# A change to a kernel

A Trainium2 kernel in raw Bass. Each change is traced through the code before it is run; then its result is given, and at the end why.

## The inputs

From the reference program:

~~~python
D_MODEL = 1024
BATCH = 1
SEQ = 128
DEPTH = 2
DEC_BATCH = 1
DEC_SEQ = 256
PAST_LEN = 128
GRID_W = 64
EPS = 1e-6
SSD_HEADS = 16
SSD_HEAD_DIM = 64
D_INNER = SSD_HEADS * SSD_HEAD_DIM
SSD_GROUPS = 2
HEADS_PER_GROUP = SSD_HEADS // SSD_GROUPS
SSD_STATE = 128
SSD_CONV = 3
SSD_CHUNK = 128
CONV_CH = D_INNER + 2 * SSD_GROUPS * SSD_STATE
MLA_HEADS = 16
Q_LORA = 384
KV_LORA = 256
QK_NOPE = 64
ROPE_DIM = 32
V_DIM = 64
ROPE_THETA = 10000.0
Q_BLOCK = 128
ATTN_SCALE = (QK_NOPE + ROPE_DIM) ** -0.5
FFT_GROUPS = 4
FFT_GROUP_W = 256
FFT_W = FFT_GROUPS * FFT_GROUP_W
D_FF = 2816
FFN_CONV = 3
N_BRANCH = 3
OFF_XBC = D_INNER
OFF_DT = OFF_XBC + CONV_CH
OFF_QD = OFF_DT + 2 * SSD_HEADS
OFF_KVD = OFF_QD + Q_LORA
OFF_FFT = OFF_KVD + KV_LORA + ROPE_DIM
IN_COLS = OFF_FFT + FFT_W
kernel_name = "hybrid_ssd_mla_fnet_diffusion_step"
~~~

The reference program's inputs, by name, type and shape:

~~~text
x_prompt: float32 [1, 128, 1024]
x_sample: float32 [1, 256, 1024]
cache_ckv: float32 [1, 2, 128, 256]
cache_kpe: float32 [1, 2, 128, 32]
state_ssm: float32 [1, 2, 2, 16, 64, 128]
c: float32 [1, 1024]
c_ctx: float32 [1024]
w_ada: float32 [2, 1024, 6144]
b_ada: float32 [2, 6144]
g_pre_mix: float32 [2, 1024]
g_post_mix: float32 [2, 1024]
g_pre_ffn: float32 [2, 1024]
g_post_ffn: float32 [2, 1024]
w_in: float32 [2, 1024, 4288]
w_gate: float32 [2, 1024, 3072]
b_gate: float32 [2, 3072]
w_o: float32 [2, 1024, 1024]
conv_ssd_w: float32 [2, 3, 1536]
conv_ssd_b: float32 [2, 1536]
dt_bias: float32 [2, 2, 16]
a_log: float32 [2, 2, 16]
d_skip: float32 [2, 16]
g_ssd_norm: float32 [2, 1024]
w_ssd_out: float32 [2, 1024, 1024]
g_q_norm: float32 [2, 384]
w_q_up: float32 [2, 384, 1536]
g_kv_norm: float32 [2, 256]
w_kv_up: float32 [2, 256, 2048]
w_mla_out: float32 [2, 1024, 1024]
w_fft_out: float32 [2, 1024, 1024]
w_up: float32 [2, 1024, 5632]
conv_ffn_w: float32 [2, 3, 5632]
conv_ffn_b: float32 [2, 5632]
w_down: float32 [2, 2816, 1024]
~~~

## The kernel

This version passes the check below. Parts that the changes do not touch are left out, as marked.

~~~python
from contextlib import ExitStack
import numpy as np
import concourse.bass as bass
from concourse import mybir
F32 = mybir.dt.float32
F32R = mybir.dt.float32r
BF16 = mybir.dt.bfloat16
ALU = mybir.AluOpType
ACT = mybir.ActivationFunctionType
AX = mybir.AxisListType
P = 128
LAYERS = 2
CTX, LAT, PAST = 128, 256, 128
T = CTX + LAT
KEYS = T + PAST
D = 1024
DB = D // P
# ... lines 18 to 22 left out
QL, KVL = 384, 256
QB, KVB = QL // P, KVL // P
XBC_B = 12
FF_B = 22
FF_H = FF_B // 2
# ... lines 28 to 31 left out
SEGS = ((0, CTX), (CTX, T))
CHUNKS = T // P
PROB = 3 * LAT + CTX
RING = 4
AHEAD = 2
STAGES = {}
TILES = 0
# ... lines 39 to 41 left out
    STAGES[_name] = (TILES, _count)
# ... lines 43 to 57 left out
for _name, _count in (("ident", 128), ("tri", 256), ("ones", 128), ("rope", T), ("dft_ch", 2 * 512),
# ... lines 59 to 62 left out
N_DFT = N_CONSTS - N_KEPT
class Signal:
    def __init__(self, sem, per_layer):
# ... lines 66 to 72 stand in the diff
    ctx = ExitStack()
    with ctx:
        def sb(name, shape, dt=F32):
# ... lines 76 to 78 left out
        def signal(name, per_layer):
            return Signal(sem(name), per_layer)
# ... lines 81 to 89 left out
        coef = sb("coef", [P, 6, DB, 2])
        h_hi = sb("h_hi", [P, DB, T], F32R)
        h_lo = sb("h_lo", [P, DB, T], F32R)
        in_hi = sb("in_hi", [P, DB * T + KVB * KEYS + QB * T], F32R)
        in_lo = sb("in_lo", [P, DB * T + KVB * KEYS + QB * T], F32R)
        y_hi, y_lo = (v[:, 0:FF_H * T].rearrange("p (k n) -> p k n", k=FF_H) for v in (in_hi, in_lo))
        kvq_hi, kvq_lo = (v[:, DB * T:] for v in (in_hi, in_lo))
        wide = sb("wide", [P, DB, T])
        mix = sb("mix", [P, DB, T])
        root = sb("root", [P, T])
        rstd = sb("rstd", [P, T])
# ... lines 101 to 104 left out
        low = mix[:, 0:KVB + QB, :]
# ... lines 106 to 148 left out
        ps = ctx.enter_context(nc.psum_tensor("ps", [P, 8, 512], F32))
# ... lines 150 to 157 left out
        ones = const("ones")
# ... lines 159 to 165 left out
        q_hi = kvq_hi[:, KVB * KEYS:].rearrange("p (k n) -> p k n", k=QB)
        q_lo = kvq_lo[:, KVB * KEYS:].rearrange("p (k n) -> p k n", k=QB)
# ... lines 168 to 172 left out
        used = signal("used", TILES)
        taken = signal("taken", TILES)
# ... lines 175 to 181 stand in the diff
        side_used = signal("side_used", SIDE)
# ... lines 183 to 189 stand in the diff
        kvq_hi_made = signal("kvq_hi_made", 5)
        kvq_lo_made = signal("kvq_lo_made", 5)
        y_value = signal("y_value", 2 * DB)
        y_hi_made = signal("y_hi_made", 4 * DB + FF_B)
        y_lo_made = signal("y_lo_made", 4 * DB + FF_B)
# ... lines 195 to 243 left out
        ch_made = signal("ch_made", CHUNKS * GROUPS)
        ch_taken = signal("ch_taken", CHUNKS * GROUPS)
# ... lines 246 to 254 stand in the diff
        mixed = signal("mixed", 1 + 2 * DB)
        dve_chain = signal("dve_chain", DVE_LINKS)
        act_chain = signal("act_chain", ACT_LINKS)
        def through(eng, stage, body):
            t, count = STAGES[stage]
            first, end = t, t + count
            while t % RING and t < end:
                body(t, t // RING, t % RING, t - first)
                t += 1
            turns = (end - t) // RING
            if turns > 1:
                with eng.Fori(0, turns) as r:
                    for j in range(RING):
                        body(r * RING + (t + j), r + t // RING, j, r * RING + (t + j - first))
                t += turns * RING
            while t < end:
                body(t, t // RING, t % RING, t - first)
# ... lines 272 to 277 stand in the diff
            settle(dve, dve_marks)
            return dve.engine_nop()
        def spread(ap, n):
            return ap.unsqueeze(2).broadcast_to([ap.shape[0], ap.shape[1], n])
        def repeat(ap, n):
            return ap.unsqueeze(1).broadcast_to([ap.shape[0], n, ap.shape[1]])
        def ssd(pe, L):
            for c in range(CHUNKS):
# ... lines 286 to 288 left out
                if c == 1:
                    pe.wait_ge(rows_out.sem, rows_out.at(L, 5))
# ... lines 291 to 306 left out
            pe.matmul(ps[:, 3, 96:192], ones, dts[:, 1, :], start=True, stop=True).then_inc(acum_sums.sem, 1)
# ... lines 308 to 337 left out
            def rows(u):
                c, g, d = UNITS[u]
                if u >= 2:
                    pe.wait_ge(decay_ready.sem, decay_ready.at(L, u - 1))
                for h in range(HALF):
                    bank = ps[:, 4 + 2 * (u % 2) + h // 4, :]
                    if h % 4 == 0:
                        pe.matmul(bank, ident_bf[:, :], repeat(far_bf[:, d, :], 4), start=True, stop=False)
                    at = c * 32 + d * 16 + g * HALF + h
                    for i in range(3):
                        m = pe.matmul(bank[:, h % 4 * P:(h % 4 + 1) * P],
                                      dta_parts[:, i, at:at + 1].broadcast_to([P, P]), tri_bf[:, d, :],
                                      start=False, stop=(h % 4 == 3 and i == 2))
                m.then_inc(rows_made.sem, 1)
# ... lines 352 to 367 left out
        def attention(pe, L, half, product, weights, tile_in):
            t0 = STAGES[f"heads{half}"][0]
            for i in range(4):
# ... lines 371 to 377 left out
                m.then_inc(used.sem, 1)
            for i in range(2):
# ... lines 380 to 384 left out
                m.then_inc(used.sem, 1)
            for i in range(2):
                t = t0 + 6 + i
                tile_in(L, t)
                for s in range(KEYS // P):
                    cols = slice(s * P, (s + 1) * P)
                    parts = []
# ... lines 392 to 395 left out
                m.then_inc(used.sem, 1)
# ... lines 397 to 447 left out
        def fourier(pe, L):
# ... lines 449 to 459 left out
            for b in range(DB):
                g, w = b // 2, (b % 2) * P
                if b >= 4:
                    pe.wait_ge(y_lo_made.sem, y_lo_made.at(L, 2 * DB + b - 3))
# ... lines 464 to 474 left out
        def up_stage(eng, half, body):
            t, count = STAGES[f"up{half}"]
            first, end = t, t + count
# ... lines 478 to 505 left out
        def lagged(eng, first, count, body):
            for t in range(first, first + RING):
                body(t, t // RING, t % RING, t - first)
            sub_stage(eng, first + RING, count - RING, lambda t, turn, j, k: body(t, turn, j, k + RING))
# ... lines 510 to 513 left out
        def gates(L, act, refill, stage, branch):
            def body(t, turn, j, k, i, is_gate):
                refill(L, t, turn, j)
                if is_gate:
                    act.wait_ge(taken.sem, taken.at(L, t + AHEAD))
                    act.activation(gate[:, :], ps[:, 2 * (j % 2), 0:T], ACT.Sigmoid,
                                   bias=param_at("b_gate", i + branch * DB, 1, 0)).then_inc(gate_made.sem, 1)
            pairs(act, stage, body)
        def pairs(eng, stage, body):
            t, count = STAGES[stage]
            first, end = t, t + count
# ... lines 525 to 536 left out
        def ssd_act(L, act, link):
# ... lines 538 to 552 left out
            for u, (c, g, d) in enumerate(UNITS):
# ... lines 554 to 558 left out
                for h in range(HALF):
                    at = c * 32 + d * 16 + g * HALF + h
                    m = act.activation(decay[:, u % 2 * HALF + h, :],
                                       ps[:, 4 + 2 * (u % 2) + h // 4, h % 4 * P:(h % 4 + 1) * P], ACT.Exp,
                                       bias=dts[:, 3, at:at + 1])
                m.then_inc(decay_ready.sem, 1)
        def attention_act(L, act, refill, half):
# ... lines 566 to 589 left out
            def max_row(h):
                act.wait_ge(max_turned.sem, max_turned.at(L, base + h + 1))
                act.activation(q_t[96:97, h, :], ps[96:97, 6, 0:T], ACT.Copy, scale=-1.0).then_inc(max_in.sem, 1)
# ... lines 593 to 606 left out
        def o_hi(L, b):
            nc.scalar.wait_ge(o_ready.sem, o_ready.at(L, 2 * b + 2))
            nc.scalar.activation(y_hi[:, b, :], wide[:, b, :], ACT.Copy).then_inc(y_hi_made.sem, 1)
        def y_los(L, n, value):
            dve = nc.vector
            for k in range(DB):
                dve.wait_ge(y_hi_made.sem, y_hi_made.at(L, n * DB + k + 1))
                dve.tensor_tensor(y_lo[:, k, :], value(k), y_hi[:, k, :].bitcast(F32), ALU.subtract)\
                   .then_inc(y_lo_made.sem, 1)
        def merge(L, stage, branch):
            dve = nc.vector
            def body(t, turn, j, k, i, is_gate):
# ... lines 619 to 621 left out
                if is_gate:
                    dve.wait_ge(gate_made.sem, gate_made.at(L, i + branch * DB + 1))
                    after(dve).then_inc(taken.sem, 1)
                    return
                dve.wait_ge(used.sem, used.at(L, t + 1))
                bank = ps[:, 2 * (j % 2), 0:T]
                if branch == 0:
                    dve.tensor_tensor(mix[:, i, :], gate[:, :], bank, ALU.mult).then_inc(taken.sem, 1)
                else:
                    dve.wait_ge(mixed.sem, mixed.at(L, i + (1 + (branch - 1) * DB)))
                    dve.tensor_tensor(gated[:, :], gate[:, :], bank, ALU.mult).then_inc(taken.sem, 1)
                    dve.wait_ge(taken.sem, taken.at(L, t + 1 + AHEAD))
                    dve.tensor_tensor(mix[:, i, :], mix[:, i, :], gated[:, :], ALU.add).then_inc(mixed.sem, 1)
            pairs(dve, stage, body)
            if branch == 0:
                after(dve).then_inc(mixed.sem, 1)
        def ssd_dve(L, dve, link):
# ... lines 639 to 732 left out
            for u, (c, g, d) in enumerate(UNITS):
                dve.wait_ge(decay_ready.sem, decay_ready.at(L, u + 1))
                buf = decay[:, u % 2 * HALF:(u % 2 + 1) * HALF, :]
                dve.tensor_tensor(buf, buf, repeat(cb[:, 2 * c + g, :], HALF), ALU.mult).then_inc(weighted.sem, 1)
# ... lines 737 to 743 left out
        def attention_dve(L, dve, link, split, tick_taken, half):
            t0 = STAGES[f"heads{half}"][0]
            for i in range(4):
# ... lines 747 to 755 left out
                dve.tensor_tensor(q_t[64:96, 2 * i:2 * i + 2, :], ps[64:96, b:b + 2, 0:T], repeat(rope[64:96, :], 2),
                                  ALU.mult).then_inc(q_rot.sem, 1)
                dve.wait_ge(q_rot.sem, q_rot.at(L, n + 2))
                tick_taken()
                dve.tensor_tensor(q_t[64:96, 2 * i:2 * i + 2, :], q_t[64:96, 2 * i:2 * i + 2, :], rot[64:96, :, :],
                                  ALU.add).then_inc(q_rot.sem, 1)
# ... lines 762 to 773 left out
            def o_lo(b):
                dve.wait_ge(y_hi_made.sem, y_hi_made.at(L, DB + b + 1))
                dve.tensor_tensor(y_lo[:, b, :], wide[:, b, :], y_hi[:, b, :].bitcast(F32), ALU.subtract)\
                   .then_inc(y_lo_made.sem, 1)
# ... lines 778 to 783 left out
            def normalise(h):
                dve.wait_ge(o_made.sem, o_made.at(L, base + h + 1))
                bank = ps[:, 4 + h % 2, 0:T]
# ... lines 787 to 808 left out
        def _(sp):
# ... lines 810 to 820 left out
        def _(pool):
# ... lines 822 to 824 left out
            def side_load(L, g):
                if g == 4:
                    pool.wait_ge(h_lo_made.sem, h_lo_made.at(L, DB))
# ... lines 828 to 841 left out
            with pool.Fori(0, LAYERS) as L:
# ... lines 843 to 858 left out
                pool.dma_start(o_ckv[L], ckv[:, :, 0:CTX]).then_inc(stored, 16)
# ... lines 860 to 871 left out
                settle(pool, pool_marks)
                pool.memset(v_tok[:, :, :, 1, :], 1.0).then_inc(kpe_spread.sem, 1)
                pool.wait_ge(kpe_spread.sem, kpe_spread.at(L, 2))
                settle(pool, pool_marks)
                pool.tensor_copy(k_t[64:96, :, :], repeat(kpe[64:96, :], HALF)).then_inc(kpe_spread.sem, 1)
                pool.wait_ge(o_made.sem, o_made.at(L, HEADS))
                settle(pool, pool_marks)
# ... lines 879 to 885 stand in the diff
            for j in range(AHEAD):
                pool.wait_ge(arrived[j].sem, 16 * (LAYERS * TURNS + 1))
        @block.tensor
        def _(pe):
            def product(out, blocks, first=True, last=True):
                for i, (ah, al, bh, bl) in enumerate(blocks):
                    start, stop = first and i == 0, last and i == len(blocks) - 1
                    pe.matmul(out, ah, bh, start=start, stop=False)
                    pe.matmul(out, ah, bl, start=False, stop=False)
                    m = pe.matmul(out, al, bh, start=False, stop=stop)
                return m
            def weights(j, k, n=P, at=None):
                lo = k * P if at is None else at
                return w_hi[:, j % AHEAD, lo:lo + n], w_lo[:, j % AHEAD, lo:lo + n]
            def tile_in(L, t):
                pe.wait_ge(lo_made.sem, lo_made.at(L, t + 1))
# ... lines 902 to 924 stand in the diff
                pe.wait_ge(side_in[g % 2].sem, side_in[g % 2].at(L, SIDE_ARRIVED[g]))
                for i in range(SIDE_TILES):
                    if g in (4, 5):
                        tile = side_three[g][:, i * 1024:(i + 1) * 1024] if i < 3 else side_last
                    else:
                        tile = side_slot[g % 2][:, i, :]
                    for kk in range(DB):
                        m = pe.matmul(ps[0:8, 5 + g % 2, 0:P], cond_pad[:, kk, 6 - 2 * i:14 - 2 * i],
                                      tile[:, kk * P:(kk + 1) * P], start=(i == 0 and kk == 0),
                                      stop=(i == SIDE_TILES - 1 and kk == DB - 1))
                m.then_inc(side_used.sem, 1)
            def columns(L, v):
                pe.wait_ge(rows_out.sem, rows_out.at(L, 2 * v + 2))
                if v:
                    pe.wait_ge(cols_taken.sem, cols_taken.at(L, v))
                for p in range(2):
                    m = pe.matmul(ps[:, 4, 8 * p:8 * p + 8], mod_rows[:, p, :], ident[0:8, 0:8], start=True, stop=True)
                m.then_inc(cols_made.sem, 1)
            pe.wait_ge(loaded, 48)
            pe.wait_ge(cond_ready, 2)
            pe.wait_ge(side_used.sem, 2)
# ... lines 946 to 1002 stand in the diff
                        pe.wait_ge(y_lo_made.sem, y_lo_made.at(L, 4 * DB + half * FF_H + 1 + k))
                        for b in range(DB):
                            wh, wl = weights(j, b)
                            m = product(ps[:, b, 0:T], [(wh, wl, y_hi[:, k, :], y_lo[:, k, :])],
                                        first=(k == 0), last=(k == FF_H - 1))
                        m.then_inc(used.sem, 1)
                    t0 = STAGES[f"down{half}"][0]
                    for k in range(FF_H):
# ... lines 1011 to 1018 stand in the diff
            def link(L, ins):
                steps[0] += 1
                ins.then_inc(act_chain.sem, 1)
                act.wait_ge(act_chain.sem, act_chain.at(L, steps[0]))
            def refill(L, t, turn, j):
                act.wait_ge(used.sem, used.at(L, t + 1))
                nxt = (j + AHEAD) % RING
                act.wait_ge(arrived[nxt].sem, arrived[nxt].at(L, 16 * (turn + (j + AHEAD) // RING + 1)))
                act.activation(w_hi[:, j % AHEAD, :], raw[:, nxt, :], ACT.Copy).then_inc(hi_made.sem, 1)
            def idle(L, stage):
                through(act, stage, lambda t, turn, j, k: refill(L, t, turn, j))
            def rows(L, g):
                act.wait_ge(side_used.sem, side_used.at(L, g + 3))
# ... lines 1032 to 1043 stand in the diff
            act.activation(cond_pad[:, :, 6:8], cond[:, :, :], ACT.Silu).then_inc(cond_ready, 1)
            for t in range(AHEAD):
                act.wait_ge(arrived[t].sem, 16)
# ... lines 1047 to 1058 stand in the diff
                       .then_inc(conv_mid.sem, 1)
                def xbc_silu(j, k):
                    act.wait_ge(conv_done.sem, conv_done.at(L, k + 1))
                    act.activation(xbc[:, k, :], conv[:, j % 2, :], ACT.Silu).then_inc(silu_done.sem, 1)
                def proj(t, turn, j, k):
                    refill(L, t, turn, j)
                    if not (isinstance(k, int) and k < 2):
# ... lines 1066 to 1069 left out
                t0 = STAGES["proj"][0]
                lagged(act, t0, XBC_B, proj)
                for k in range(XBC_B, 18):
                    t = t0 + k
                    refill(L, t, t // RING, t % RING)
                    if k == XBC_B:
                        xbc_silu(k - 1, k - 1)
                        bank = ps[:, 2 * (t % 2), :]
# ... lines 1078 to 1089 stand in the diff
                ssd_act(L, act, link)
# ... lines 1091 to 1104 stand in the diff
                def f_tile(t, turn, j, k):
                    refill(L, t, turn, j)
                    act.activation(wide[:, k, :], ps[:, 2 * (j % 2), 0:T], ACT.Copy).then_inc(f_ready.sem, 1)
                through(act, "f", f_tile)
                for i in range(CHUNKS * GROUPS):
                    act.wait_ge(ch_made.sem, ch_made.at(L, i + 1))
                    act.activation(f_ch[:, i // GROUPS, i % GROUPS, :], ps[:, 4 + i % 4, :], ACT.Copy)\
                       .then_inc(ch_taken.sem, 1)
                for b in range(DB):
# ... lines 1114 to 1137 stand in the diff
                        if a:
                            act.wait_ge(conv_done.sem, conv_done.at(L, k + (XBC_B + base + 1)))
                            act.activation(gate[:, :], conv[:, j % 2, :], ACT.Silu).then_inc(silu_done.sem, 1)
                        else:
                            act.wait_ge(ag_value.sem, ag_value.at(L, i + (half * FF_H + 1)))
                            act.activation(y_hi[:, i, :], gated[:, :], ACT.Copy).then_inc(y_hi_made.sem, 1)
                    def up(t, turn, j, k, a, i, half=half, base=base):
                        refill(L, t, turn, j)
                        first = isinstance(k, int)
                        if a and not (first and k < 2):
                            act.wait_ge(silu_done.sem, silu_done.at(L, i + (XBC_B + DB + half * FF_H)))
                        if not a and not (first and k < 2):
                            act.wait_ge(ag_value.sem, ag_value.at(L, i + half * FF_H))
                        centre(L, j, "ffn_w", "ffn_b", k + base)
                        if not (first and k == 0):
# ... lines 1153 to 1168 stand in the diff
            steps = [0]
            def link(L, ins):
                steps[0] += 1
                ins.then_inc(dve_chain.sem, 1)
                dve.wait_ge(dve_chain.sem, dve_chain.at(L, steps[0]))
# ... lines 1174 to 1177 left out
            def lo_part(out, value, hi):
                return dve.tensor_tensor(out, value, hi.bitcast(F32), ALU.subtract)
            def tick_taken():
                after(dve).then_inc(taken.sem, 1)
# ... lines 1182 to 1196 stand in the diff
                out = coef[:, 3 * which + (1, 0, 2)[kind], :, :]
                m = dve.tensor_tensor(out if kind == 0 else mod[:, :, :],
                                      ps[:, 4, 0:16].rearrange("p (k s) -> p k s", s=2),
                                      spread(param("b_ada", v * DB, DB), 2), ALU.add)
                m.then_inc(cols_taken.sem, 1)
                dve.wait_ge(cols_taken.sem, cols_taken.at(L, v + 1))
                if kind == 1:
                    link(L, dve.scalar_tensor_tensor(
                        out=out, in0=mod[:, :, :], scalar=1.0,
                        in1=spread(param(("g_pre_mix", "g_pre_ffn")[which], 0, DB), 2), op0=ALU.add, op1=ALU.mult))
                elif kind == 2:
# ... lines 1208 to 1220 stand in the diff
                for lo, hi in SEGS:
                    m = dve.scalar_tensor_tensor(out=buf[:, lo + 1:hi], in0=bank[:, lo:hi - 1],
                                                 scalar=param_at(w_name, k, 3, 0), in1=buf[:, lo + 1:hi],
                                                 op0=ALU.mult, op1=ALU.add)
                m.then_inc(conv_left.sem, 1)
                dve.wait_ge(conv_left.sem, conv_left.at(L, n + 1))
                for lo, hi in SEGS:
                    m = dve.scalar_tensor_tensor(out=buf[:, lo:hi - 1], in0=bank[:, lo + 1:hi],
# ... lines 1229 to 1237 left out
            for d in range(2):
                dve.tensor_copy(tri_bf[:, d, :], tri[d])
                dve.tensor_scalar(far_bf[:, d, :], tri[d], 1.0, 1e30, ALU.subtract, ALU.mult)
# ... lines 1241 to 1244 left out
                   .then_inc(lo_made.sem, 1)
            for _ in range(AHEAD):
# ... lines 1247 to 1259 stand in the diff
                    taps(L, k, j, "conv_w", k, None)
                t0 = STAGES["proj"][0]
# ... lines 1262 to 1266 left out
                bank = ps[:, 2 * (j % 2), :]
                dve.tensor_tensor(gated[64:96, :], bank[32:64, 0:T], rope[32:64, :], ALU.mult).then_inc(kpe_ready.sem, 1)
                dve.tensor_tensor(kpe[64:96, 0:T], bank[64:96, 0:T], rope[64:96, :], ALU.mult).then_inc(kpe_ready.sem, 1)
                dve.wait_ge(kpe_ready.sem, kpe_ready.at(L, 2))
                tick_taken()
                dve.tensor_tensor(kpe[64:96, 0:T], kpe[64:96, 0:T], gated[64:96, :], ALU.add).then_inc(kpe_ready.sem, 1)
                for k in range(KVB + QB):
# ... lines 1274 to 1276 left out
                    dve.wait_ge(used.sem, used.at(L, t + 1))
                    dve.tensor_copy(low[:, k, :], ps[:, 2 * (j % 2), 0:T]).then_inc(taken.sem, 1)
# ... lines 1279 to 1282 left out
                after(dve).then_inc(ckv_ready.sem, 1)
                for k in range(KVB):
                    after(dve).then_inc(kvq_value.sem, 1)
# ... lines 1286 to 1289 left out
                for k in range(QB):
                    dve.scalar_tensor_tensor(out=low[:, KVB + k, :], in0=low[:, KVB + k, :], scalar=param("g_q", k),
                                             in1=rstd[:, :], op0=ALU.mult, op1=ALU.mult).then_inc(kvq_value.sem, 1)
                for k in range(QB):
                    dve.wait_ge(kvq_hi_made.sem, kvq_hi_made.at(L, KVB + k + 1))
                    lo_part(q_lo[:, k, :], low[:, KVB + k, :], q_hi[:, k, :]).then_inc(kvq_lo_made.sem, 1)
                ssd_dve(L, dve, link)
                def z_tile(t, turn, j, k):
                    split(L, t, turn, j)
                    dve.wait_ge(silu_done.sem, silu_done.at(L, XBC_B + k + 1))
                    dve.tensor_tensor(wide[:, k, :], wide[:, k, :], conv[:, j % 2, :], ALU.mult).then_inc(y_value.sem, 1)
# ... lines 1301 to 1303 left out
                for k in range(DB):
                    dve.scalar_tensor_tensor(out=wide[:, k, :], in0=wide[:, k, :], scalar=param("g_ssd", k),
                                             in1=rstd[:, :], op0=ALU.mult, op1=ALU.mult).then_inc(y_value.sem, 1)
# ... lines 1307 to 1312 left out
                through(dve, "f", lambda t, turn, j, k: (split(L, t, turn, j),
# ... lines 1314 to 1316 left out
                merge(L, "out_fft", 2)
                y_los(L, 3, lambda k: mix[:, k, :])
                through(dve, "w_o", lambda t, turn, j, k: (split(L, t, turn, j),
                                                          dve.wait_ge(wo_ready.sem, wo_ready.at(L, k + 1)),
# ... lines 1321 to 1331 stand in the diff
                        dve.wait_ge(y_hi_made.sem, y_hi_made.at(L, i + (4 * DB + half * FF_H + 1)))
                        lo_part(y_lo[:, i, :], gated[:, :], y_hi[:, i, :]).then_inc(y_lo_made.sem, 1)
                    def up(t, turn, j, k, a, i, half=half):
                        split(L, t, turn, j)
                        taps(L, k + (XBC_B + half * FF_B), j, "ffn_w", k + half * FF_B, None)
                        if a:
                            if not (isinstance(i, int) and i == 0):
                                ag_lo(i - 1)
                        else:
                            if not (isinstance(i, int) and i == 0):
                                dve.wait_ge(y_lo_made.sem, y_lo_made.at(L, i + (4 * DB + half * FF_H)))
                            dve.wait_ge(silu_done.sem, silu_done.at(L, i + (XBC_B + DB + half * FF_H + 1)))
                            dve.tensor_tensor(gated[:, :], gate[:, :], conv[:, j % 2, :], ALU.mult)\
# ... lines 1345 to 1366 stand in the diff
    i = np.arange(n)
    angle = 2 * np.pi * ((i[:, None] * i[None, :]) % n) / n
    return np.cos(angle) * scale, np.sin(angle) * scale
# ... lines 1370 to 1374 left out
def constant_tables():
    out = np.zeros((P, N_CONSTS), np.float32)
    def put(name, value):
        at, n = CONSTS[name]
# ... lines 1379 to 1395 left out
    _, sign = rope_swap()
# ... lines 1397 to 1402 left out
def pack_weights(w):
    tiles = np.zeros((LAYERS * TILES, P, 1024), np.float32)
    swap, _ = rope_swap()
# ... lines 1406 to 1413 left out
        def cols(matrix, at, n=P):
# ... lines 1415 to 1433 left out
        for half in range(2):
# ... lines 1435 to 1451 left out
def pack_params(w):
    out = np.zeros((LAYERS, P, N_PARAMS), np.float32)
    def put(name, value):
        at, n = PARAMS[name]
        out[:, :, at:at + n] = value.transpose(1, 0, 2)
    def columns(v):
        return v.reshape(LAYERS, -1, P).transpose(2, 0, 1)
# ... lines 1459 to 1507 left out
~~~

## The check

Each version is built for the chip and then run in the instruction-level simulator with its race detector on. The run must end, and the outputs must be finite and agree with the reference within bounds. A version can fail by a data race, a semaphore race, a deadlock, NaN or inf, wrong values, a read of memory that it has not written, or a refusal by the build. The simulator fills memory that was never written with NaN and refuses most reads of bytes that still belong to an earlier tile.

## Change 1, to the kernel above

~~~diff
--- before.py
+++ after.py
@@ -66,7 +66,9 @@
         self.sem, self.per_layer = sem, per_layer
     def at(self, layer, n):
         return layer * self.per_layer + n
-DVE_LINKS = 61
+NORM_BLOCKS = (DB, KVB, QB, DB, DB, DB, DB)
+DOWN_ORDER = (7, 0, 1, 2, 3, 4, 5, 6)
+DVE_LINKS = 57
 ACT_LINKS = 0
 def build_program(nc, a_x, a_cond, a_state, a_ckv, a_kpe, a_params, a_consts, a_weights, a_ada,
                   o_x, o_ckv, o_kpe, o_state):
@@ -175,7 +177,7 @@
         ready = sem("ready")
         cond_ready = sem("cond_ready")
         pool_marks, pe_marks, dve_marks = sem("pool_marks"), sem("pe_marks"), sem("dve_marks")
-        squares = signal("squares", 7)
+        squares = signal("squares", sum(NORM_BLOCKS))
         sums = signal("sums", 7)
         roots = signal("roots", 7)
         side_in = [Signal(sem(f"side_in{i}"), 112) for i in range(2)]
@@ -183,7 +185,10 @@
         rows_out = signal("rows_out", SIDE)
         cols_made = signal("cols_made", SIDE // 2)
         cols_taken = signal("cols_taken", SIDE // 2)
+        cols_used = signal("cols_used", 2)
+        scaled_by = signal("scaled_by", 4 * DB)
         h_value = signal("h_value", 2 * DB)
+        h_latent = signal("h_latent", 2 * DB)
         h_hi_made = signal("h_hi_made", 2 * DB)
         h_lo_made = signal("h_lo_made", 2 * DB)
         kvq_value = signal("kvq_value", 5)
@@ -246,9 +251,10 @@
         pos_made = signal("pos_made", DB)
         wo_ready = signal("wo_ready", DB)
         down_made = signal("down_made", 2)
-        down_taken = signal("down_taken", 2)
-        x_ready = signal("x_ready", 1)
-        x_mid = signal("x_mid", 1)
+        down_taken = signal("down_taken", 1 + DB)
+        down_taken_act = signal("down_taken_act", 1)
+        x_ready = signal("x_ready", DB)
+        x_mid = signal("x_mid", DB)
         dt_abs = signal("dt_abs", 1)
         dt_exp = signal("dt_exp", 2)
         to_end = signal("to_end", 1)
@@ -272,6 +278,12 @@
                 t += 1
         def at_tile(slot, name="raw"):
             return raw[:, slot % RING, :]
+        def anew(eng, L):
+            number = eng.alloc_register()
+            eng.reg_mov(number, L)
+            return eng.snap(number, min_val=0, max_val=LAYERS - 1)
+        def squares_at(L, n, i):
+            return squares.at(L, sum(NORM_BLOCKS[:n - 1]) + i)
         def settle(eng, mark):
             eng.sem_inc(mark, 1)
         def after(dve):
@@ -879,7 +891,7 @@
                 pool.dma_start(dft, a_consts[:, N_KEPT:]).then_inc(dft_in.sem, 16)
                 for g in range(6, SIDE):
                     side_load(L, g)
-            pool.wait_ge(x_ready.sem, LAYERS * x_ready.per_layer)
+            pool.wait_ge(x_ready.sem, x_ready.at(LAYERS, DB))
             pool.dma_start(o_x, x[:, :, :]).then_inc(stored, 16)
             pool.wait_ge(stored, 16 * (2 * LAYERS + 1))
             pool.wait_ge(state_out.sem, LAYERS * 32)
@@ -902,23 +914,34 @@
                 pe.wait_ge(taken.sem, taken.at(L, t + 1))
             def bank(j):
                 return 2 * (j % AHEAD)
-            def project(L, stage, hi, lo, n=T):
+            def tile_product(t, j, hi, lo, parts=None):
+                for kk in range(DB):
+                    if parts:
+                        pe.wait_ge(parts[0].sem, parts[1] + kk)
+                    m = product(ps[:, bank(j), 0:T], [(*weights(j, kk), hi[:, kk, :], lo[:, kk, :])],
+                                first=(kk == 0), last=(kk == DB - 1))
+                m.then_inc(used.sem, 1)
+            def project(L, stage, hi, lo, parts=None, behind=None):
                 def body(t, turn, j, k):
                     tile_in(L, t)
-                    product(ps[:, bank(j), 0:n], [(*weights(j, kk), hi[:, kk, 0:n], lo[:, kk, 0:n])
-                                                  for kk in range(DB)]).then_inc(used.sem, 1)
+                    tile_product(t, j, hi, lo, parts if isinstance(k, int) and k == 0 else None)
+                    if behind:
+                        behind(k)
                 through(pe, stage, body)
-            def norm_sum(L, n, blocks, sq):
-                pe.wait_ge(squares.sem, squares.at(L, n))
-                for kk in range(blocks):
-                    m = pe.matmul(ps[:, 7, 0:T], ones, sq[:, kk, :], start=(kk == 0), stop=(kk == blocks - 1))
-                m.then_inc(sums.sem, 1)
-            def out_project(L, stage):
+            def norm_sum(L, n, sq, order=None, only=None):
+                blocks = NORM_BLOCKS[n - 1]
+                order = order or range(blocks)
+                for i in range(blocks) if only is None else only:
+                    pe.wait_ge(squares.sem, squares_at(L, n, i + 1))
+                    m = pe.matmul(ps[:, 7, 0:T], ones, sq[:, order[i], :], start=(i == 0), stop=(i == blocks - 1))
+                    if i == blocks - 1:
+                        m.then_inc(sums.sem, 1)
+            def out_project(L, stage, branch):
                 def body(t, turn, j, k):
                     tile_in(L, t)
-                    hi, lo = (h_hi, h_lo) if j % 2 == 0 else (y_hi, y_lo)
-                    product(ps[:, bank(j), 0:T], [(*weights(j, kk), hi[:, kk, :], lo[:, kk, :])
-                                                  for kk in range(DB)]).then_inc(used.sem, 1)
+                    first = isinstance(k, int) and k == 1
+                    tile_product(t, j, *((h_hi, h_lo) if j % 2 == 0 else (y_hi, y_lo)),
+                                 (y_lo_made, y_lo_made.at(L, branch * DB + 1)) if first else None)
                 assert STAGES[stage][0] % 2 == 0
                 through(pe, stage, body)
             def side(L, g):
@@ -946,57 +969,49 @@
             with pe.Fori(0, LAYERS) as L:
                 side(L, 0)
                 side(L, 1)
-                norm_sum(L, 1, DB, wide)
+                norm_sum(L, 1, wide)
                 columns(L, 0)
                 side(L, 2)
                 side(L, 3)
                 columns(L, 1)
-                pe.wait_ge(h_lo_made.sem, h_lo_made.at(L, DB))
-                settle(pe, pe_marks)
-                project(L, "proj", h_hi, h_lo)
-                norm_sum(L, 2, KVB, mix[:, KVB + QB:, :])
+                project(L, "proj", h_hi, h_lo, (h_lo_made, h_lo_made.at(L, 1)))
+                norm_sum(L, 2, mix[:, KVB + QB:, :])
                 side(L, 4)
-                norm_sum(L, 3, QB, mix[:, KVB + QB:, :])
+                norm_sum(L, 3, mix[:, KVB + QB:, :])
                 ssd(pe, L)
                 pe.wait_ge(y_added.sem, y_added.at(L, 2 * CHUNKS - 1))
-                project(L, "z", h_hi, h_lo)
-                norm_sum(L, 4, DB, mix)
+                project(L, "z", h_hi, h_lo,
+                        behind=lambda k: norm_sum(L, 4, mix, only=(k - 2,)) if k >= 2 else None)
+                norm_sum(L, 4, mix, only=(DB - 2, DB - 1))
                 side(L, 5)
-                pe.wait_ge(y_lo_made.sem, y_lo_made.at(L, DB))
-                out_project(L, "out_ssd")
+                out_project(L, "out_ssd", 0)
                 columns(L, 2)
                 pe.wait_ge(cols_taken.sem, cols_taken.at(L, 3))
                 attention(pe, L, 0, product, weights, tile_in)
                 attention(pe, L, 1, product, weights, tile_in)
-                pe.wait_ge(y_lo_made.sem, y_lo_made.at(L, 2 * DB))
-                out_project(L, "out_mla")
+                out_project(L, "out_mla", 1)
                 project(L, "f", h_hi, h_lo)
                 fourier(pe, L)
-                pe.wait_ge(y_lo_made.sem, y_lo_made.at(L, 3 * DB))
-                out_project(L, "out_fft")
+                out_project(L, "out_fft", 2)
                 side(L, 6)
-                pe.wait_ge(y_lo_made.sem, y_lo_made.at(L, 4 * DB))
-                project(L, "w_o", y_hi, y_lo)
-                norm_sum(L, 5, DB, mix)
+                project(L, "w_o", y_hi, y_lo, (y_lo_made, y_lo_made.at(L, 3 * DB + 1)),
+                        behind=lambda k: norm_sum(L, 5, mix, only=(k - 1,)) if k else None)
+                norm_sum(L, 5, mix, only=(DB - 1,))
                 side(L, 7)
                 columns(L, 3)
                 side(L, 8)
-                norm_sum(L, 6, DB, mix)
+                norm_sum(L, 6, mix)
                 side(L, 9)
                 columns(L, 4)
-                pe.wait_ge(h_lo_made.sem, h_lo_made.at(L, 2 * DB))
                 for half in range(2):
                     if half:
                         pe.wait_ge(down_taken.sem, down_taken.at(L, 1))
-                        side(L, 11)
-                    project(L, f"up{half}", h_hi, h_lo)
+                        pe.wait_ge(down_taken_act.sem, down_taken_act.at(L, 1))
+                    project(L, f"up{half}", h_hi, h_lo, None if half else (h_lo_made, h_lo_made.at(L, DB + 1)))
+                    side(L, 10 + half)
+                    pe.wait_ge(rows_out.sem, rows_out.at(L, 11 + half))
                     if half == 0:
-                        side(L, 10)
                         pe.wait_ge(cols_taken.sem, cols_taken.at(L, 5))
-                        pe.wait_ge(rows_out.sem, rows_out.at(L, 11))
-                    else:
-                        columns(L, 5)
-                        pe.wait_ge(cols_taken.sem, cols_taken.at(L, 6))
                     pe.wait_ge(taken.sem, taken.at(L, STAGES[f"down{half}"][0] + AHEAD))
                     def down(t, turn, j, k, half=half):
                         pe.wait_ge(lo_made.sem, lo_made.at(L, t + 1))
@@ -1011,8 +1026,8 @@
                         down(t0 + k, (t0 + k) // RING, (t0 + k) % RING, k)
                     m = pe.matmul(ps[0:1, 7, 510:511], ones[:, 0:1], ones[:, 0:1], start=True, stop=True)
                     m.then_inc(down_made.sem, 1)
-                pe.wait_ge(down_taken.sem, down_taken.at(L, 2))
-                norm_sum(L, 7, DB, mix)
+                norm_sum(L, 7, mix, DOWN_ORDER)
+                columns(L, 5)
         @block.scalar
         def _(act):
             steps = [0]
@@ -1032,12 +1047,28 @@
                 if g >= 2:
                     act.wait_ge(cols_made.sem, cols_made.at(L, g // 2))
                 act.activation(mod_rows[:, g % 2, :], ps[0:8, 5 + g % 2, 0:P], ACT.Copy).then_inc(rows_out.sem, 1)
-            def norm(L, n, src, width, sq, groups=()):
+            def square(sq, src):
                 act.activation(sq, src, ACT.Square).then_inc(squares.sem, 1)
-                for g in groups:
-                    rows(L, g)
+            def norm(L, n, width):
                 act.wait_ge(sums.sem, sums.at(L, n))
-                act.activation(root[:, :], ps[:, 7, 0:T], ACT.Sqrt, scale=1.0 / width, bias=eps[:, 0:1]).then_inc(roots.sem, 1)
+                act.activation(root[:, :], ps[:, 7, 0:T], ACT.Sqrt, scale=1.0 / width, bias=eps[:, 0:1])\
+                   .then_inc(roots.sem, 1)
+            def modulate(L, which):
+                def hi(k):
+                    n = which * DB + k + 1
+                    act.wait_ge(h_value.sem, h_value.at(L, n))
+                    act.wait_ge(h_latent.sem, h_latent.at(L, n))
+                    act.activation(h_hi[:, k, :], wide[:, k, :], ACT.Copy).then_inc(h_hi_made.sem, 1)
+                for k in range(DB):
+                    act.wait_ge(scaled_by.sem, scaled_by.at(L, 2 * which * DB + k + 1))
+                    if k == 0:
+                        act.wait_ge(cols_used.sem, cols_used.at(L, which + 1))
+                    act.activation(wide[:, k, CTX:T], wide[:, k, CTX:T], ACT.Identity,
+                                   scale=coef[:, 3 * which, k, 1:2], bias=coef[:, 3 * which + 1, k, 1:2])\
+                       .then_inc(h_latent.sem, 1)
+                    if k:
+                        hi(k - 1)
+                hi(DB - 1)
             eps = stat[:, 63:64]
             act.wait_ge(loaded, 48)
             act.wait_ge(ready, 1)
@@ -1047,12 +1078,15 @@
                 act.activation(w_hi[:, t, :], raw[:, t, :], ACT.Copy).then_inc(hi_made.sem, 1)
             with act.Fori(0, LAYERS) as L:
                 act.wait_ge(params_in.sem, params_in.at(L, 16))
-                norm(L, 1, x[:, :, :], D, wide[:, :, :], (0, 1))
+                for k in range(DB):
+                    act.wait_ge(x_ready.sem, x_ready.at(L, k + 1))
+                    square(wide[:, k, :], x[:, k, :])
+                rows(L, 0)
+                rows(L, 1)
+                norm(L, 1, D)
                 rows(L, 2)
                 rows(L, 3)
-                for k in range(DB):
-                    act.wait_ge(h_value.sem, h_value.at(L, k + 1))
-                    act.activation(h_hi[:, k, :], wide[:, k, :], ACT.Copy).then_inc(h_hi_made.sem, 1)
+                modulate(L, 0)
                 def centre(L, j, w_name, b_name, k):
                     act.activation(conv[:, j % 2, :], ps[:, 2 * (j % 2), 0:T], ACT.Identity,
                                    scale=param_at(w_name, k, 3, 1), bias=param_at(b_name, k, 1, 0))\
@@ -1078,12 +1112,17 @@
                         act.activation(dt_t[:, :], bank[0:32, 0:T], ACT.Copy)
                         act.activation(kpe_raw[64:96, :], bank[64:96, 0:CTX], ACT.Copy).then_inc(misc_copied.sem, 1)
                 act.wait_ge(taken.sem, taken.at(L, t0 + 18 + AHEAD))
-                norm(L, 2, low[:, 0:KVB, :], KVL, mix[:, KVB + QB:KVB + QB + KVB, :])
+                for k in range(KVB):
+                    square(mix[:, KVB + QB + k, :], low[:, k, :])
+                norm(L, 2, KVL)
                 act.wait_ge(kvq_value.sem, kvq_value.at(L, 2))
                 act.wait_ge(cache_in.sem, cache_in.at(L, 32))
                 for k in range(KVB):
                     act.activation(ckv_hi[:, k, :], ckv[:, k, :], ACT.Copy).then_inc(kvq_hi_made.sem, 1)
-                norm(L, 3, low[:, KVB:, :], QL, mix[:, KVB + QB:, :], (4,))
+                for k in range(QB):
+                    square(mix[:, KVB + QB + k, :], low[:, KVB + k, :])
+                rows(L, 4)
+                norm(L, 3, QL)
                 act.wait_ge(kvq_value.sem, kvq_value.at(L, 5))
                 for k in range(QB):
                     act.activation(q_hi[:, k, :], low[:, KVB + k, :], ACT.Copy).then_inc(kvq_hi_made.sem, 1)
@@ -1091,14 +1130,20 @@
                 def z_tile(t, turn, j, k):
                     refill(L, t, turn, j)
                     act.activation(conv[:, j % 2, :], ps[:, 2 * (j % 2), 0:T], ACT.Silu).then_inc(silu_done.sem, 1)
+                    if k:
+                        z_square(k - 1)
+                def z_square(k):
+                    act.wait_ge(y_value.sem, y_value.at(L, k + 1))
+                    square(mix[:, k, :], wide[:, k, :])
                 through(act, "z", z_tile)
-                act.wait_ge(y_value.sem, y_value.at(L, DB))
-                norm(L, 4, wide[:, :, :], D, mix[:, :, :])
-                act.wait_ge(y_value.sem, y_value.at(L, 2 * DB))
+                z_square(DB - 1)
+                norm(L, 4, D)
                 for k in range(DB):
+                    act.wait_ge(y_value.sem, y_value.at(L, DB + k + 1))
                     act.activation(y_hi[:, k, :], wide[:, k, :], ACT.Copy).then_inc(y_hi_made.sem, 1)
                 rows(L, 5)
                 gates(L, act, refill, "out_ssd", 0)
+                L = anew(act, L)
                 attention_act(L, act, refill, 0)
                 attention_act(L, act, refill, 1)
                 gates(L, act, refill, "out_mla", 1)
@@ -1114,24 +1159,29 @@
                     act.wait_ge(pos_made.sem, pos_made.at(L, b + 1))
                     act.activation(y_hi[:, b, :], ps[:, 4 + b % 4, 0:T], ACT.Copy).then_inc(y_hi_made.sem, 1)
                 gates(L, act, refill, "out_fft", 2)
-                act.wait_ge(mixed.sem, mixed.at(L, 1 + 2 * DB))
                 for k in range(DB):
+                    act.wait_ge(mixed.sem, mixed.at(L, 1 + DB + k + 1))
+                    if k == 0:
+                        act.wait_ge(used.sem, used.at(L, STAGES["w_o"][0]))
                     act.activation(y_hi[:, k, :], mix[:, k, :], ACT.Copy).then_inc(y_hi_made.sem, 1)
                 rows(L, 6)
                 def wo_tile(t, turn, j, k):
                     refill(L, t, turn, j)
+                    if k == 0:
+                        act.wait_ge(y_lo_made.sem, y_lo_made.at(L, 4 * DB))
+                    square(mix[:, k, :], ps[:, 2 * (j % 2), 0:T])
                     act.activation(wide[:, k, :], ps[:, 2 * (j % 2), 0:T], ACT.Copy).then_inc(wo_ready.sem, 1)
                 through(act, "w_o", wo_tile)
-                act.wait_ge(wo_ready.sem, wo_ready.at(L, DB))
-                act.wait_ge(y_lo_made.sem, y_lo_made.at(L, 4 * DB))
-                norm(L, 5, wide[:, :, :], D, mix[:, :, :])
+                L = anew(act, L)
+                norm(L, 5, D)
                 rows(L, 7)
-                act.wait_ge(x_mid.sem, x_mid.at(L, 1))
-                norm(L, 6, x[:, :, :], D, mix[:, :, :], (8,))
+                for k in range(DB):
+                    act.wait_ge(x_mid.sem, x_mid.at(L, k + 1))
+                    square(mix[:, k, :], x[:, k, :])
+                rows(L, 8)
+                norm(L, 6, D)
                 rows(L, 9)
-                for k in range(DB):
-                    act.wait_ge(h_value.sem, h_value.at(L, DB + k + 1))
-                    act.activation(h_hi[:, k, :], wide[:, k, :], ACT.Copy).then_inc(h_hi_made.sem, 1)
+                modulate(L, 1)
                 for half in range(2):
                     base = half * FF_B
                     def finish(j, k, a, i, half=half, base=base):
@@ -1153,16 +1203,17 @@
                             finish(j + 1, k - 1, not a, i if not a else i - 1)
                     up_stage(act, half, up)
                     finish(STAGES[f"up{half}"][0] + FF_B - 1, FF_B - 1, False, FF_H - 1)
-                    if half == 0:
-                        rows(L, 10)
+                    rows(L, 10 + half)
                     t0 = STAGES[f"down{half}"][0]
                     for k in range(FF_H):
                         refill(L, t0 + k, (t0 + k) // RING, (t0 + k) % RING)
                     if half == 0:
-                        rows(L, 11)
-                act.wait_ge(down_taken.sem, down_taken.at(L, 2))
-                norm(L, 7, wide[:, :, :], D, mix[:, :, :])
-                act.wait_ge(x_ready.sem, x_ready.at(L, 1))
+                        act.wait_ge(down_made.sem, down_made.at(L, 1))
+                        act.activation(wide[:, 4:8, :], ps[:, 4:8, 0:T], ACT.Copy).then_inc(down_taken_act.sem, 1)
+                for i, b in enumerate(DOWN_ORDER):
+                    act.wait_ge(down_taken.sem, down_taken.at(L, i + 2))
+                    square(mix[:, b, :], wide[:, b, :])
+                norm(L, 7, D)
             assert steps[0] == ACT_LINKS, steps
         @block.vector
         def _(dve):
@@ -1182,15 +1233,23 @@
             def norm(L, n):
                 dve.wait_ge(roots.sem, roots.at(L, n))
                 link(L, dve.reciprocal(rstd[:, :], root[:, :]))
+            def times_rstd(n, k, src):
+                dve.tensor_tensor(wide[:, k, :], src[:, k, :], rstd[:, :], ALU.mult).then_inc(scaled_by.sem, 1)
             def modulate(L, which):
-                for k in range(DB):
-                    for s, (lo, hi) in enumerate(SEGS):
-                        m = dve.tensor_scalar(wide[:, k, lo:hi], wide[:, k, lo:hi], coef[:, 3 * which, k, s:s + 1],
-                                              coef[:, 3 * which + 1, k, s:s + 1], ALU.mult, ALU.add)
-                    m.then_inc(h_value.sem, 1)
-                for k in range(DB):
+                def lo(k):
                     dve.wait_ge(h_hi_made.sem, h_hi_made.at(L, which * DB + k + 1))
                     lo_part(h_lo[:, k, :], wide[:, k, :], h_hi[:, k, :]).then_inc(h_lo_made.sem, 1)
+                times_rstd(L, 0, x)
+                for k in range(DB):
+                    if k + 1 < DB:
+                        times_rstd(L, k + 1, x)
+                    dve.wait_ge(scaled_by.sem, scaled_by.at(L, 2 * which * DB + k + 1))
+                    dve.tensor_scalar(wide[:, k, 0:CTX], wide[:, k, 0:CTX], coef[:, 3 * which, k, 0:1],
+                                      coef[:, 3 * which + 1, k, 0:1], ALU.mult, ALU.add).then_inc(h_value.sem, 1)
+                    if k >= 2:
+                        lo(k - 2)
+                lo(DB - 2)
+                lo(DB - 1)
             def vector(L, v):
                 which, kind = v // 3, v % 3
                 dve.wait_ge(cols_made.sem, cols_made.at(L, v + 1))
@@ -1208,13 +1267,16 @@
                     link(L, dve.tensor_tensor(out, mod[:, :, :],
                                               spread(param(("g_post_mix", "g_post_ffn")[which], 0, DB), 2), ALU.mult))
             def residual(L, which, signal_):
-                link(L, dve.tensor_tensor(wide[:, :, :], wide[:, :, :], repeat(rstd[:, :], DB), ALU.mult))
+                times_rstd(L, 0, wide)
                 for k in range(DB):
+                    if k + 1 < DB:
+                        times_rstd(L, k + 1, wide)
+                    dve.wait_ge(scaled_by.sem, scaled_by.at(L, (2 * which + 1) * DB + k + 1))
                     for s, (lo, hi) in enumerate(SEGS):
                         m = dve.scalar_tensor_tensor(out=x[:, k, lo:hi], in0=wide[:, k, lo:hi],
                                                      scalar=coef[:, 3 * which + 2, k, s:s + 1], in1=x[:, k, lo:hi],
                                                      op0=ALU.mult, op1=ALU.add)
-                m.then_inc(signal_.sem, 1)
+                    m.then_inc(signal_.sem, 1)
             def taps(L, n, j, w_name, k, last):
                 dve.wait_ge(conv_mid.sem, conv_mid.at(L, n + 1))
                 bank, buf = ps[:, 2 * (j % 2), :], conv[:, j % 2, :]
@@ -1247,13 +1309,15 @@
                 tick_taken()
                 after(dve).then_inc(side_used.sem, 1)
             after(dve).then_inc(caches_free.sem, 1)
+            for _ in range(DB):
+                after(dve).then_inc(x_ready.sem, 1)
             with dve.Fori(0, LAYERS) as L:
                 dve.wait_ge(params_in.sem, params_in.at(L, 16))
                 settle(dve, dve_marks)
                 norm(L, 1)
-                link(L, dve.tensor_tensor(wide[:, :, :], x[:, :, :], repeat(rstd[:, :], DB), ALU.mult))
                 vector(L, 0)
                 vector(L, 1)
+                after(dve).then_inc(cols_used.sem, 1)
                 modulate(L, 0)
                 def conv_tile(t, turn, j, k):
                     split(L, t, turn, j)
@@ -1321,11 +1385,11 @@
                                                           tick_taken()))
                 norm(L, 5)
                 residual(L, 0, x_mid)
-                dve.wait_ge(x_mid.sem, x_mid.at(L, 1))
+                dve.wait_ge(x_mid.sem, x_mid.at(L, DB))
                 vector(L, 3)
                 norm(L, 6)
-                link(L, dve.tensor_tensor(wide[:, :, :], x[:, :, :], repeat(rstd[:, :], DB), ALU.mult))
                 vector(L, 4)
+                after(dve).then_inc(cols_used.sem, 1)
                 modulate(L, 1)
                 for half in range(2):
                     def ag_lo(i, half=half):
@@ -1345,22 +1409,24 @@
                                .then_inc(ag_value.sem, 1)
                     up_stage(dve, half, up)
                     ag_lo(FF_H - 1)
-                    if half:
-                        vector(L, 5)
                     t0 = STAGES[f"down{half}"][0]
                     for k in range(FF_H):
                         split(L, t0 + k, (t0 + k) // RING, (t0 + k) % RING)
                         tick_taken()
                     dve.wait_ge(down_made.sem, down_made.at(L, half + 1))
                     if half == 0:
-                        dve.tensor_copy(wide[:, :, :], ps[:, :, 0:T]).then_inc(down_taken.sem, 1)
+                        dve.tensor_copy(wide[:, 0:4, :], ps[:, 0:4, 0:T]).then_inc(down_taken.sem, 1)
                         dve.wait_ge(down_taken.sem, down_taken.at(L, 1))
+                        dve.wait_ge(down_taken_act.sem, down_taken_act.at(L, 1))
                     else:
-                        dve.tensor_tensor(wide[:, :, :], wide[:, :, :], ps[:, :, 0:T], ALU.add)\
-                           .then_inc(down_taken.sem, 1)
+                        for b in DOWN_ORDER:
+                            dve.tensor_tensor(wide[:, b, :], wide[:, b, :], ps[:, b, 0:T], ALU.add)\
+                               .then_inc(down_taken.sem, 1)
+                dve.wait_ge(down_taken.sem, down_taken.at(L, 1 + DB))
                 norm(L, 7)
+                vector(L, 5)
                 residual(L, 1, x_ready)
-                dve.wait_ge(x_ready.sem, x_ready.at(L, 1))
+                dve.wait_ge(x_ready.sem, x_ready.at(L, 2 * DB))
                 after(dve).then_inc(caches_free.sem, 1)
             assert steps[0] == DVE_LINKS, steps
 def dft(n, scale):
~~~

### Trace

1. Hunks in order. Constants: `NORM_BLOCKS`, `DOWN_ORDER`, `DVE_LINKS` 61 to 57.
 Signals: `squares` per block; new `cols_used`, `scaled_by`, `h_latent`, `down_taken_act`; `down_taken`, `x_ready`, `x_mid` widened.
 Helpers: `anew` copies L into a register; `squares_at`.
 Pool: final `x_ready` wait.
 PE: `tile_product` takes per-block waits `parts`; `project`, `norm_sum`, `out_project` rewritten; whole-tensor waits on `h_lo_made` and `y_lo_made` removed; `side` 11 and `columns` 5 moved.
 ACT: `square`/`norm` split, `modulate` does latent columns of `wide`, squares per block, half the down copy (banks 4 to 7).
 DVE: `times_rstd`, a pipelined `modulate`, per-block `residual`, down adds per bank, `vector(L, 5)` moved.

2. Link count. Four linked multiplications go: before `vector(L, 0)`, before `vector(L, 4)`, and one in each of two `residual` calls. 61 - 4 = 57, and `vector(L, 5)` only moves. The assertion agrees.

3. `squares`. The blocks sum to 8+2+3+8+8+8+8 = 45. ACT issues 8, 2, 3, 8, 8, 8, 8 squares in that order. For n=4, i=1 the wait is 45L+14, the fourteenth square. The last for n=7 is 45L+45. Counts are right, and ACT alone increments.

4. `x_ready`. DVE adds 8 before the loop, then 8 per layer. ACT at L=0 waits 1..8; at L=1 it waits 9..16, given by residual 1 of layer 0. DVE ends with `x_ready.at(L, 2 * DB)` = 16, 24. Pool waits `x_ready.at(LAYERS, DB)` = 24. Matches.

5. `scaled_by`. Order in a layer: modulate 0 (1..8), residual 0 (9..16), modulate 1 (17..24), residual 1 (25..32). The bases `2 * which * DB` = 0, 16 and `(2 * which + 1) * DB` = 8, 24 fit. ACT writes `wide[:, k, CTX:T]` and DVE `wide[:, k, 0:CTX]`, which are disjoint; `hi(k)` waits for both `h_value` and `h_latent`, and DVE's `lo(k)` waits on `h_hi_made`. So within ACT and DVE the rebuilt modulation is ordered.

6. Now the PE side of that. Removed: `pe.wait_ge(h_lo_made.sem, h_lo_made.at(L, DB))` before `project(L, "proj", ...)`. In its place stands `(h_lo_made, h_lo_made.at(L, 1))`, applied only through `parts if isinstance(k, int) and k == 0 else None`. Does `k` arrive as the Python integer 0 in this stage?

7. Where does proj start? The table lines are left out, but the printed lines fix it. Before the loop ACT fills `w_hi[:, t, :]` for t in 0..1, and `refill(L, t, ...)` for tile t converts t+2 after `used.at(L, t+1)`. PE's first weight stage in a layer is proj and its `tile_in` waits `lo_made.at(L, t + 1)`. With two tiles prepared, the first consumed must be t=0. So `STAGES["proj"][0]` is 0. Its count is at least 18, from `for k in range(XBC_B, 18)`.

8. Run `through(pe, "proj", body)`: t=0, so `while t % RING and t < end` makes no trip. `turns` is at least 18 // 4 = 4, which exceeds 1, so `with eng.Fori(0, turns) as r` is entered. The body receives `r * RING + (t + j - first)` with r a device loop value. Is that an integer? The body is traced once for all trips, and `lagged` unrolls the first RING tiles precisely so that tests such as `isinstance(k, int) and k < 2` work. Thus `k` is an expression, `isinstance` is false, and `parts` is None for every looped tile, the one with k equal to 0 included. The integer tail, t=16 and 17, has k=16 and 17.

9. Does any other wait cover it? Before proj PE runs `columns(L, 1)`, which waits for `rows_out` 4 and `cols_taken` 1. The first counts ACT's fourth `rows`, ahead of `modulate(L, 0)`; the second comes inside `vector(L, 0)`, ahead of `vector(L, 1)` and DVE's modulate. `tile_in(L, 0)` waits only `lo_made` 1 and `taken` 1, both given before the layer loop for layer 0. `norm_sum(L, 1, wide)` ends earlier still. Nothing left makes PE follow `h_hi_made` or `h_lo_made`.

10. At L=0, tile 0: PE issues `product` on `h_hi[:, 0, :]` and `h_lo[:, 0, :]` right after the column transposes. DVE cannot finish `vector(L, 1)` until those transposes deliver `cols_made` 2; then come `cols_used`, ACT's latent pass, the ACT copy into `h_hi` and the DVE subtraction into `h_lo`. PE's reads and these writes have no semaphore between them. The Trainium skill's overview states that engines run independently and meet only through semaphores, so unsynchronised access to the same memory is a hazard. In time the read tends to come first, onto bytes not yet written in layer 0 as far as the printed lines show, so NaN would also follow.

11. Do the other stages share the gap? Sizes from the printed loops put z at 18, out_ssd at 26, out_mla at 58, f at 74, out_fft at 82, w_o at 98 and up0 at 106, each 2 modulo 4. Two tiles are unrolled there, so k=0 and k=1 are integers and `parts` applies; out_project's k=1 has odd j and takes `y_hi`. z and w_o have one whole turn left, so their `behind` tests see integers throughout. Of the stages given `parts`, only proj starts on a multiple of four.

12. Remaining places. z: `behind(k)` needs the square of block k-2, made by ACT at tile k-1: no cycle. w_o: `behind(k)` needs the square from tile k-1: no cycle. Down half 0: DVE copies banks 0 to 3, ACT 4 to 7, and PE waits for both signals. Half 1: bank 7 is added first by `DOWN_ORDER`, so the sum for norm 7 may open bank 7 after its read. `rows(L, 11)` needs `cols_made` 5, reached by `columns(L, 4)`. `anew` uses register calls whose behaviour the printed lines do not settle.

13. Weighing. The missing order in proj holds on every schedule, since no wait exists, and it occurs in the first layer's first weight tile. Unwritten operands and NaN are consequences of the same read, possible as the first message; with the race detector on, the unordered pair of PE read against ACT or DVE write of `h_hi`/`h_lo` is the expected report. Forecast: a data race.

Verdict before the run: it fails with a data race (chance of passing: 5 in 100).

### Result

The version read memory that it had not written, or went out of bounds.

~~~text
RuntimeError: Attempt to read data for sbuf tensor h_hi (id: 16) accessed memory that's uninitialized
~~~

## Trying a fix

Steps 6 to 10 found this fault. The tensor `h_hi` in the message is the operand of proj's first tile, where `parts` is None. The repair can give that tile an integer `k`; peeling it in `through` keeps the waits per block.

~~~diff
--- before.py
+++ after.py
@@ -262,8 +262,8 @@
         dve_chain = signal("dve_chain", DVE_LINKS)
         act_chain = signal("act_chain", ACT_LINKS)
-        def through(eng, stage, body):
+        def through(eng, stage, body, peel=0):
             t, count = STAGES[stage]
             first, end = t, t + count
-            while t % RING and t < end:
+            while (t % RING or t < first + peel) and t < end:
                 body(t, t // RING, t % RING, t - first)
                 t += 1
@@ -928,5 +928,5 @@
                     if behind:
                         behind(k)
-                through(pe, stage, body)
+                through(pe, stage, body, peel=1 if parts else 0)
             def norm_sum(L, n, sq, order=None, only=None):
                 blocks = NORM_BLOCKS[n - 1]
~~~

Tiles 0 to 3 of proj are now unrolled, so tile 0 waits for `h_lo_made` block by block, and each such signal follows `h_hi_made` of its block. Later tiles follow in queue order. The loop then starts at 4 with three turns, and tiles 16 and 17 remain; stages that start at 2 modulo 4 do not change. The open risk is a second fault behind this one, in `anew` or in an order that rests on left-out lines. Chance of passing: 77 in 100.

The patched version passed the check.

The pass confirms that tile 0's missing waits were the fault; the patched version was not run on a chip. The patch cures it and keeps the waits per block. It adds no wait beyond those that change 1 meant to emit; it unrolls proj's first four tiles and takes one turn off its loop. Proj's start at 0 and its count of 18 are inferred from the printed loops, because the stage table is left out. An integer `k` was not the only possible repair: the old wait on `h_lo_made.at(L, DB)` ahead of the stage would also order the reads, but for the whole tensor at once. Both hunks are needed together, since the second passes the argument that the first adds. The printed code shows no other stage to mend.

## Why change 1 failed

The rule, from the Trainium skill's overview, is that engines meet only through semaphores: PE needs a wait, direct or through a chain of signals, that puts its reads behind ACT's copy into `h_hi` and DVE's write of `h_lo`. Before the change, `pe.wait_ge(h_lo_made.sem, h_lo_made.at(L, DB))` stood ahead of the whole stage and held whether its index was an integer or a loop value. What a chip would do was not run.

The trace in hindsight. Steps 6 to 10 reached the cause; step 13 forecast the wrong kind of failure. It called the unordered pair "the expected report", assuming without checking that the race report precedes the read check. Step 10 had already put the read first in time, "onto bytes not yet written in layer 0". Here the read of `h_hi` executed before any write and met the uninitialized check at once.

Step 10's "NaN would also follow" was loose too, since the check refuses the read.

To carry over. When a whole-tensor wait becomes per-block waits emitted only for a Python-integer index, check that the stage's first tile is unrolled rather than traced in a device loop, or keep a wait ahead of the loop. If the freed read is a matmul's read of an SBUF tensor and runs before the first write ever, expect the uninitialized-read report ahead of a race.
